# A change to a kernel

A Trainium2 kernel in Tile for eight cores. Each change is traced through the code before it is run; then its result is given, and at the end why.

## The inputs

From the reference program:

~~~python
D_MODEL = 1024
BATCH = 1
SEQ = 256
DEPTH = 2
N_MEM = 256
HEAD_DIM = 64
MIX_WIDTH = 3 * D_MODEL // 4
MIX_HEADS = MIX_WIDTH // HEAD_DIM
MEM_WIDTH = D_MODEL - MIX_WIDTH
MEM_HEADS = 4
MEM_HEAD_DIM = MEM_WIDTH // MEM_HEADS
DECAY_LORA = 64
AAA_LORA = 64
GATE_LORA = 128
LORA_TOTAL = DECAY_LORA + AAA_LORA + GATE_LORA
RWKV_COLS = 3 * MIX_WIDTH + LORA_TOTAL
CHUNK = 128
GMLP_GROUPS = MIX_HEADS
D_FF = 11 * D_MODEL // 4
N_EXPERTS = 8
TOP_K = 2
N_A = (DEPTH + 1) // 2
N_B = DEPTH // 2
RMS_EPS = 1e-6
GN_EPS = 64e-5
LN_EPS = 1e-5
kernel_name = "hybrid_rwkv7_gmlp_memxattn_moe"
_drawn_inputs = setup_float32
def setup_float32(seed: int = 0) -> dict:
    key = jax.random.key(0)
    ks = iter(jax.random.split(key, 40))
    nrm = lambda shape, scale: jax.random.normal(next(ks), shape, jnp.float32) * scale
    gain = lambda shape: 1.0 + nrm(shape, 0.02)
    d = D_MODEL
    return {
        "x": nrm((BATCH, SEQ, d), 1.0),
        "mem": nrm((BATCH, N_MEM, d), 1.0),
        "mem_norm_g": gain((d,)),
        "norm1_g": gain((DEPTH, d)),
        "w_kv_mem": nrm((DEPTH, d, 2 * MEM_WIDTH), d ** -0.5),
        "w_out": nrm((DEPTH, d, d), d ** -0.5),
        "norm2_g": gain((DEPTH, d)),
        "rwkv_w_in": nrm((N_A, d, RWKV_COLS + MEM_WIDTH), d ** -0.5),
        "rwkv_mu": jax.random.uniform(next(ks), (N_A, RWKV_COLS), jnp.float32, 0.0, 1.0),
        "rwkv_w0": jax.random.uniform(next(ks), (N_A, MIX_WIDTH), jnp.float32, -5.0, -0.5),
        "rwkv_w2": nrm((N_A, DECAY_LORA, MIX_WIDTH), 0.5 * DECAY_LORA ** -0.5),
        "rwkv_a0": nrm((N_A, MIX_WIDTH), 0.1),
        "rwkv_a2": nrm((N_A, AAA_LORA, MIX_WIDTH), AAA_LORA ** -0.5),
        "rwkv_g2": nrm((N_A, GATE_LORA, MIX_WIDTH), GATE_LORA ** -0.5),
        "rwkv_k_k": 0.85 + nrm((N_A, MIX_WIDTH), 0.05),
        "rwkv_k_a": 1.0 + nrm((N_A, MIX_WIDTH), 0.05),
        "rwkv_r_k": nrm((N_A, MIX_HEADS, HEAD_DIM), 0.1),
        "rwkv_lnx_w": gain((N_A, MIX_WIDTH)),
        "rwkv_lnx_b": nrm((N_A, MIX_WIDTH), 0.02),
        "ffn_w_gu": nrm((N_A, d, 2 * D_FF), d ** -0.5),
        "ffn_w_down": nrm((N_A, D_FF, d), D_FF ** -0.5),
        "gmlp_w_in": nrm((N_B, d, 2 * MIX_WIDTH + MEM_WIDTH), d ** -0.5),
        "gmlp_v_ln_g": gain((N_B, MIX_WIDTH)),
        "gmlp_v_ln_b": nrm((N_B, MIX_WIDTH), 0.02),
        "gmlp_w_s": nrm((N_B, GMLP_GROUPS, CHUNK, CHUNK), 0.5 * CHUNK ** -0.5),
        "gmlp_b_s": 1.0 + nrm((N_B, GMLP_GROUPS, CHUNK), 0.02),
        "moe_router": nrm((N_B, d, N_EXPERTS), d ** -0.5),
        "moe_w_gu": nrm((N_B, N_EXPERTS, d, 2 * D_FF), d ** -0.5),
        "moe_w_down": nrm((N_B, N_EXPERTS, D_FF, d), D_FF ** -0.5),
        "final_norm_g": gain((d,)),
    }
def setup_float32(seed=0):
    import zlib
    import numpy as np
    out = dict(_drawn_inputs(seed))
    spreads = {}
    factors = {'mem_norm_g': 3.955,
     'gmlp_v_ln_g': 78.681,
     'gmlp_v_ln_b': 64.0,
     'final_norm_g': 25.167,
     'rwkv_lnx_w': 9.791,
     'rwkv_lnx_b': 9.857,
     'gmlp_b_s': 24.333,
     'norm2_g': 4.217}
    for name, (base, spread) in spreads.items():
        noise = np.random.default_rng([zlib.crc32(name.encode()), seed]).standard_normal(out[name].shape)
        drawn = base * np.exp(spread * noise) if base else spread * noise
        out[name] = __import__('jax').numpy.asarray(drawn.astype(out[name].dtype))
    for name, factor in factors.items():
        out[name] = (out[name] * factor).astype(out[name].dtype)
    return out
def setup_inputs():
    return {k: jnp.asarray(v).astype(jnp.bfloat16) for k, v in setup_float32(0).items()}
~~~

## The kernel

This version passes the check below. Parts that the changes do not touch are left out, as marked.

~~~python
import math
import concourse.bass as bass
from concourse import mybir
from concourse.kernels.custom_comms import mesh
A = mybir.AluOpType
AF = mybir.ActivationFunctionType
BF = mybir.dt.bfloat16
F32 = mybir.dt.float32
FR = mybir.dt.float32r
FH = mybir.dt.float16
AX = mybir.AxisListType
RG = [list(range(8))]
ALL = ("core_a", "core_b", "hbm")
CW = math.exp(-0.5)
def input_shard_spec():
    return {
        "w_out": (None, None, ALL),
        "ffn_w_down": (None, None, ALL),
        "moe_w_gu": (None, ALL, None, None),
        "moe_w_down": (None, ALL, None, None),
    }
def kernel(tc, ins, outs):
# ... lines 23 to 29 left out
    th_v = pid_v % 2
    pid_a = act.partition_id()
    rp_a = pid_a % 6
    EN = mybir.EngineType
    DI = mybir.DependencyInfo(mybir.DependencyClass.Sync, mybir.DependencyReason.DATA)
    with tc.sbuf_pool(name="sb", bufs=1) as sb, tc.psum_pool(name="pp", bufs=5) as pp, tc.manual_schedule(
        engines={EN.Activation, EN.SP}
    ):
        cur = [sb]
        cmB = tc.sbuf_pool(name="sbB", bufs=1)
        B = cmB.__enter__()
        def S(shape, dt, name, tag=None, pool=None):
            return (pool or cur[0]).tile(shape, dt, name=name, tag=tag or name)
        def P(name, dt=F32, tag="ps"):
            n = 512 if dt in (F32, FR) else 1024
            if tag == "ps":
                return pp.tile([128, n], dt, name=name, tag="ps")
            return pp.tile([128, n], dt, name=name, tag=tag, bufs=2 if tag == "pm" else 1)
        def mm(out, lhsT, rhs, start=True, stop=True):
            return pe.matmul(out, lhsT=lhsT, rhs=rhs, start=start, stop=stop, skip_group_check=True)
        def after(inst, *others):
            for o in others:
                tc.add_manual_dep(inst.ins, o.ins.name, DI, reason="pace")
            return inst
# ... lines 54 to 56 left out
        def aff(out, in_, pattern, base, cm, op, fill=0.0):
            pool.affine_select(out=out, in_=in_, pattern=pattern, base=base, channel_multiplier=cm, compare_op=op, fill=fill)
# ... lines 59 to 65 left out
        wv = S([128, 8, 2, 128], BF, "wv", pool=B)
# ... lines 67 to 69 left out
        pw = P("pw", tag="pw")
        def warm(n, *insts, w=512):
            for _ in range(n):
                i = mm(pw[:, 0:w], wrm[:, 0:128], wrm[:, 0:w])
                if insts:
                    after(i, *insts)
# ... lines 76 to 89 left out
        win45 = S([128, 8, 256], BF, "win45", pool=B)
        sp.dma_start(out=win45[:], in_=wsrc[:, :, 2304:2560])
        sp.dma_start(out=rowsA[3:5, :], in_=ins["rwkv_mu"][0, 2304:2560].rearrange("(j c) -> j c", j=2))
        win = [S([128, 8, 128], BF, "win%d" % i, tag="win%d" % i, pool=B) for i in range(3)]
# ... lines 94 to 96 left out
        def winload(j):
            sp.dma_start(out=win[j][:], in_=wsrc[:, :, bass.ds(rp * 128 + 768 * j, 128)])
        for i, nm in enumerate(["rwkv_w0", "rwkv_a0", "rwkv_k_k", "rwkv_k_a"]):
# ... lines 100 to 103 left out
        wq0 = S([128, 8, 64], BF, "wq0", pool=B)
        wk = S([128, 8, 2, 64], BF, "wk", pool=B)
# ... lines 106 to 116 left out
        for i, nm in enumerate(["rwkv_lnx_w", "rwkv_lnx_b"]):
# ... lines 118 to 121 left out
        for i, nm in enumerate(["gmlp_v_ln_g", "gmlp_v_ln_b"]):
# ... lines 123 to 146 left out
        def load_mgu(i):
            j, h = i // 2, i % 2
            sl = slice(2816 * h + 256 * j, 2816 * h + 256 * j + 256)
            t = mgu[h, j] = S([128, 8, 256], BF, "mgu%d_%d" % (h, j), tag="mg%d" % i, pool=sb)
            return sp.dma_start(out=t[:], in_=mgs[:, :, sl])
        def load_wdn():
            for r in range(8):
                sp.dma_start(out=wdn[:, r, 0:2, :], in_=dsrc[r, 0:256].rearrange("(j p) c -> p j c", p=128))
            sp.dma_start(out=wdn[0:96, :, 2, :], in_=dsrc[:, 256:352].rearrange("r p c -> p r c"))
        def load_l1():
            for j in (1, 0):
                sp.dma_start(out=gw[:, :, j, :].bitcast(BF), in_=gwsrc[:, :, bass.ds(rp * 128 + 768 * j, 128)])
            sp.dma_start(out=wq1[:].bitcast(BF), in_=gwsrc[:, :, bass.ds(hq * 64 + 1536, 64)])
            sp.dma_start(out=ws_sb[:], in_=ins["gmlp_w_s"][0].rearrange("g t s -> t g s")[:, bass.ds(rp * 2, 2), :])
            sp.dma_start(out=bs_sb[:], in_=ins["gmlp_b_s"][0, bass.ds(rp * 2, 2), :])
            sp.dma_start(out=rt_sb[:], in_=ins["moe_router"][0, bass.ds(pid * 128, 128), :])
            sp.dma_start(out=wo[:, 1], in_=wosrc[1])
# ... lines 164 to 166 left out
        def prefetch(n, *insts):
            for _ in range(n):
                if nmg[0] < lim[0]:
                    d = load_mgu(nmg[0])
                    nmg[0] += 1
                    if insts:
                        after(d, *insts)
# ... lines 174 to 184 left out
        maskA = S([128, 4, 128], BF, "maskA", pool=B)
        maskB = S([128, 4, 128], BF, "maskB", pool=B)
        bdr = S([128, 128], FR, "bdr")
# ... lines 188 to 190 left out
        rst = S([128, 256], F32, "rst", pool=B)
# ... lines 192 to 214 left out
        cols = {}
        def mkcol(nm, rows, n, tag, *deps):
            pr = P("pr" + nm, BF, tag=tag)
            after(pe.transpose(pr[:, 0:n], rows[:], ident[0:n, 0:n]), *deps)
            c = S([128, n], F32, "col" + nm, pool=sb)
            dve.tensor_copy(out=c[:], in_=pr[:, 0:n])
            return c
        colG = mkcol("G", rowsG, 16, "pm")
        colA = colB = colC = None
        def C(i):
            if i < 16:
                return colG[:, i : i + 1]
            if 48 <= i < 53:
                return colA[:, i - 48 : i - 47]
            if 53 <= i < 57:
                return colB[:, i - 53 : i - 52]
            if 57 <= i < 60:
                return colC[:, i - 22 : i - 21]
            if i < 48:
                return colC[:, i - 16 : i - 15]
            return colC[:, i - 28 : i - 27]
        c1 = S([128, 16], F32, "c1")
        D = lambda i: c1[:, i : i + 1]
        cur[0] = B
        cmF = tc.manual_schedule(engines={EN.PE, EN.DVE, EN.Pool})
        cmF.__enter__()
        nT = S([128, 8, 256], FH, "nT")
        sx = S([128, 2], F32, "sx")
        pm = S([128, 5, 256], F32, "pm")
        xjk = pm[:, 0:2, :].rearrange("p a t -> p (a t)").bitcast(BF)
        i_nt = []
        for a in range(2):
            act.activation(xjk, x_sb[:, a, :], AF.Square, accum_out=sx[:, a : a + 1])
        def xT(a, k0, kn, eng):
            px_ = P("pxt", BF)
            ts = slice(a * 128, a * 128 + 128)
            for k in range(kn):
                pe.transpose(px_[:, k * 128 : k * 128 + 128], x_sb[:, a, (k0 + k) * 128 : (k0 + k) * 128 + 128], ident[:])
            if eng is dve:
                i_nt.append(dve.tensor_mul(
                    out=nT[:, k0 : k0 + kn, ts], in0=px_[:, 0 : kn * 128].rearrange("p (k t) -> p k t", t=128),
                    in1=colG[:, k0 : k0 + kn].unsqueeze(2).to_broadcast([128, kn, 128])))
            else:
                for k in range(kn):
                    act.activation(nT[:, k0 + k, ts], px_[:, k * 128 : k * 128 + 128], AF.Copy, scale=colG[:, k0 + k : k0 + k + 1])
        onesr = S([128, 128], FR, "onesr", pool=sb)
        def rsq_cols(src, nm):
            a_ = S([128, 2], F32, nm + "a")
            dve.tensor_scalar(out=a_[:], in0=src, scalar1=1.0 / 1024, scalar2=1e-6, op0=A.mult, op1=A.add)
            b_ = S([128, 2], F32, nm + "b")
            pool.tensor_tensor(out=b_[:], in0=a_[:], in1=mhalf[:], op=A.pow)
            return b_
        def bcast_cols(b_, nm, tag):
            dg = S([128, 2, 128], FR, nm + "dg", tag="n_dg")
            for a in range(2):
                dve.tensor_scalar(out=dg[:, a, :], in0=ident[:], scalar1=b_[:, a : a + 1], scalar2=None, op0=A.mult)
            p_ = P(nm + "p", tag=tag)
            mm(p_[:, 0:256], onesr[:], dg[:].rearrange("p a t -> p (a t)"))
            o = S([128, 256], F32, nm + "o", pool=sb if nm == "rsm" else None)
            act.copy(out=o[:], in_=p_[:, 0:256])
            return o
        xT(0, 0, 8, dve)
        dve.tensor_copy(out=onesr[:], in_=onesb[:])
        xT(1, 0, 4, act)
        xT(1, 4, 4, dve)
        warm(5, i_nt[0])
        rsx_b = rsq_cols(sx[:], "rsx")
        colA = mkcol("A", rowsA, 6, "pm")
        dve.tensor_scalar(out=c1[:, 0:5], in0=colA[:, 0:5], scalar1=-1.0, scalar2=1.0, op0=A.mult, op1=A.add)
        pmo = P("pmo", BF, tag="pm")
        for a in range(2):
            pe.transpose(pmo[:, a * 128 : a * 128 + 128], mo_sb[:, a, :], ident[:])
        sqo = S([128, 256], BF, "sqo")
        act.activation(sqo[:], pmo[:, 0:256], AF.Square)
        mto = S([128, 256], FH, "mto")
        act.activation(mto[:], pmo[:, 0:256], AF.Copy, scale=colA[:, 5:6])
        rsx = bcast_cols(rsx_b, "rsx", "ps")
        psm = P("psm", tag="pm")
        for a in range(2):
            mm(psm[:, a : a + 1], sqo[:, a * 128 : a * 128 + 128], onesb[:, 0:1], a == 0, True)
        stm = S([128, 2], F32, "stm")
        act.copy(out=stm[:], in_=psm[:, 0:2])
        memT = S([128, 8, 256], FH, "memT")
        stmg = S([128, 8, 2], F32, "stmg")
        def gather_part(dst, src, pattern="R p f -> S p R f"):
            mesh.tile_mesh_allgather_device(tc, dst, src, pattern, replica_groups=RG)
        with tc.collective(replica_groups=RG, shared_outs=[memT[:], stmg[:]], sems=2) as cc:
            i1 = cc.remote_dma_broadcast_einops(memT[:], mto[:], remote_sem=cc.sems[1], repeat="R p f -> S p R f")
            i2 = cc.remote_dma_broadcast_einops(stmg[:], stm[:], remote_sem=cc.sems[0], repeat="R p f -> S p R f")
            cc.wait_inc(cc.sems[1], i1, acquire=[memT[:]])
            cc.wait_inc(cc.sems[0], i2, acquire=[stmg[:]])
        r_, k_, v_, wa_, gd_ = [pm[:, i, :] for i in range(5)]
        wab = S([128, 256], FH, "wab")
        pjs, pps = {}, {}
        def proj_mm(i):
            ps = P("proj")
            for k in range(8):
                w = win[i][:, k, :] if i < 3 else win45[:, k, (i - 3) * 128 : (i - 2) * 128]
                last = mm(ps[:, 0:256], w, nT[:, k, :], k == 0, k == 7)
            pps[i] = ps
            return last
        def proj_s(i):
            ps = pps[i]
            pjs[i] = B.tile([128, 256], F32, name="pjs", tag="pjs", bufs=2)
            dve.tensor_mul(out=pjs[i][:], in0=ps[:, 0:256], in1=rsx[:])
            if i in (1, 3):
                dve.tensor_scalar(out=pm[:, i, :], in0=pjs[i][:], scalar1=D(i), scalar2=None, op0=A.mult)
            else:
                act.activation(pm[:, i, :], pjs[i][:], AF.Copy, scale=D(i))
        def proj_l(i):
            return dve.scalar_tensor_tensor(out=pm[:, i, 1:256], in0=pjs[i][:, 0:255], scalar=C(48 + i), in1=pm[:, i, 1:256], op0=A.mult, op1=A.add)
        proj_mm(3)
        proj_s(3)
        proj_l(3)
        dve.tensor_copy(out=wab[64:128, :], in_=wa_[64:128, :])
        act.activation(wab[0:64, :], wa_[0:64, :], AF.Tanh)
        proj_mm(4)
        proj_s(4)
        colB = mkcol("B", rowsB, 4, "pm")
        dve.tensor_scalar(out=c1[:, 5:9], in0=colB[:, 0:4], scalar1=0.5, scalar2=None, op0=A.mult)
        dve.tensor_scalar(out=c1[:, 9:10], in0=c1[:, 8:9], scalar1=-1.0, scalar2=1.0, op0=A.mult, op1=A.add)
        proj_l(4)
        pz = P("pz")
        mm(pz[:, 0:256], wa2[:, 0:128], wab[:])
        mm(pz[:, 256:512], wa2[:, 128:256], wab[:])
        tw = S([128, 256], F32, "tw")
        act.activation(tw[:], pz[:, 0:256], AF.Tanh, scale=0.5, bias=D(5))
        ta = S([128, 256], F32, "ta")
        act.activation(ta[:], pz[:, 256:512], AF.Tanh, scale=0.5, bias=D(6))
        tw1 = tw
        dve.tensor_scalar(out=tw1[:], in0=tw[:], scalar1=1.0, scalar2=None, op0=A.add)
        t1 = S([128, 256], F32, "t1")
        pool.tensor_scalar(out=t1[:], in0=ta[:], scalar1=D(8), scalar2=D(9), op0=A.mult, op1=A.add)
        proj_mm(1)
        tg = S([128, 256], F32, "tg")
        act.activation(tg[:], gd_, AF.Tanh, scale=0.5)
        act.preload_act_table_set("natural_log_exp_and_others")
        cum = S([128, 256], F32, "cum")
        dve.tensor_tensor_scan(out=cum[:], data0=rst[:], data1=tw1[:], initial=0.0, op0=A.mult, op1=A.add)
        proj_s(1)
        proj_l(1)
        kkr = S([128, 256], F32, "kkr", tag="kkn")
        dve.tensor_scalar(out=kkr[:], in0=k_, scalar1=C(55), scalar2=None, op0=A.mult)
        sqk = S([128, 256], FR, "sqk")
        dve.tensor_mul(out=sqk[:], in0=kkr[:], in1=kkr[:])
        cux = S([128, 256], F32, "cux", tag="gts")
        dve.tensor_sub(out=cux[:], in0=cum[:], in1=tw1[:])
        kp = S([128, 256], F32, "kp")
        pool.tensor_mul(out=kp[:], in0=t1[:], in1=k_)
        proj_mm(0)
        pk = P("pk")
        mm(pk[:, 0:256], bdr[:], sqk[:])
        rn = S([128, 256], F32, "rn")
        dve.tensor_scalar(out=rn[:], in0=pk[:, 0:256], scalar1=1e-24, scalar2=None, op0=A.max)
        i_pj = proj_mm(2)
        proj_s(0)
        proj_l(0)
        EW = S([128, 256], F32, "EW")
        EI = S([128, 256], F32, "EI")
        EX = S([128, 256], F32, "EX")
        act.activation(EI[:], cum[:], AF.Exp, scale=CW / 2)
        act.activation(EX[:], cux[:], AF.Exp, scale=-CW / 2)
        act.activation(rn[:], rn[:], AF.Ln, scale=float(2**20))
        act.activation(rn[:], rn[:], AF.Exp, scale=-0.5, bias=l10[:])
        ar = S([128, 2, 256], FR, "ar")
        al, rho = ar[:, 0, :], ar[:, 1, :]
        bn = S([128, 256], FR, "bn")
        ka = S([128, 256], FR, "ka")
        bt = S([128, 256], F32, "bt", tag="an")
        act.activation(EW[:], cum[:], AF.Exp, scale=-CW / 2)
        i_ka = dve.tensor_mul(out=ka[:], in0=kp[:], in1=EI[:])
        proj_s(2)
        kkn = kkr
        dve.tensor_mul(out=kkn[:], in0=kkr[:], in1=rn[:])
        dve.tensor_mul(out=al, in0=kkn[:], in1=EX[:])
        dve.scalar_tensor_tensor(out=bt[:], in0=ta[:], scalar=1.0, in1=kkn[:], op0=A.add, op1=A.mult)
        dve.scalar_tensor_tensor(out=bn[:], in0=bt[:], scalar=-0.5, in1=EI[:], op0=A.mult, op1=A.mult)
        i_rho = dve.tensor_mul(out=rho, in0=r_, in1=EW[:])
        prefetch(2, i_ka)
        UY = [S([128, 4, 128], FH, "UY%d" % h, tag="UY%d_0" % h) for h in range(2)]
        KR = [S([128, 4, 128], FH, "KR%d" % h) for h in range(2)]
        RK = [S([128, 2, 128], FH, "RK%d" % h) for h in range(2)]
        fl = "p i t -> p (i t)"
        for h in range(2):
            hp = slice(64 * h, 64 * h + 64)
            pu = P("pu")
            for a in range(2):
                ts = slice(a * 128, a * 128 + 128)
                mm(pu[:, a * 128 : a * 128 + 128], bn[hp, ts], al[hp, ts])
                mm(pu[:, 256 + a * 128 : 384 + a * 128], al[hp, ts], bn[hp, ts])
            dve.tensor_mul(out=UY[h][:].rearrange(fl), in0=pu[:], in1=maskA[:].rearrange(fl))
        XY = [[UY[h], S([128, 4, 128], FH, "UY%d_1" % h, tag=["win0", "win2"][h]), S([128, 4, 128], FH, "UY%d_2" % h, tag=["win1", "win45"][h])] for h in range(2)]
        def squaring(h, lev):
            nx = 1 + (lev % 2)
            xi = 0 if lev == 0 else 3 - nx
            X = XY[h][xi]
            if lev < 5:
                px = P("px")
                for a in range(2):
                    mm(px[:, a * 128 : a * 128 + 128], X[:, 2 + a, :], X[:, a, :])
                dve.tensor_copy(out=XY[h][nx][:, 0:2, :].rearrange(fl), in_=px[:, 0:256])
                if lev < 4:
                    py = P("py")
                    for a in range(2):
                        mm(py[:, a * 128 : a * 128 + 128], X[:, a, :], X[:, 2 + a, :])
                    act.copy(out=XY[h][nx][:, 2:4, :].rearrange(fl), in_=py[:, 0:256])
        squaring(0, 0)
        squaring(1, 0)
        proj_l(2)
        msum = S([128, 2], F32, "msum")
        dve.reduce_sum(out=msum[:], in_=stmg[:].rearrange("p r f -> p f r"), axis=AX.X)
        rsm_b = rsq_cols(msum[:], "rsm")
        pks = []
        for h in range(2):
            hp = slice(64 * h, 64 * h + 64)
            pkk = P("pkk")
            for a in range(2):
                ts = slice(a * 128, a * 128 + 128)
                mm(pkk[:, a * 128 : a * 128 + 128], ka[hp, ts], al[hp, ts])
                mm(pkk[:, 256 + a * 128 : 384 + a * 128], bn[hp, ts], rho[hp, ts])
            dve.tensor_mul(out=KR[h][:].rearrange(fl), in0=pkk[:], in1=maskB[:].rearrange(fl))
        tkm = S([128, 2, 3, 128], FR, "tkm")
        MT = S([128, 3, 128], FR, "MT")
        NW = S([128, 3, 128], FR, "NW")
# ... lines 439 to 441 left out
        vt = S([128, 2, 128], FH, "vt")
        kT = [S([64, 256], FH, "kT%d" % l, pool=sb) for l in range(2)]
        vm = S([128, 2, 2, 128], FH, "vm", pool=sb)
        rkf = [S([128, 256], F32, "rkf%d" % h, tag=["sqk", "t1"][h]) for h in range(2)]
        def mem_k(l, kk):
            if 0 in kk:
                kps[l] = P("pkm", tag="pm")
            for k in kk:
                mm(kps[l][0:64, 0:256], wk[:, k, l, :], memT[:, k, :], k == 0, k == 7)
            if 7 in kk:
                dve.tensor_mul(out=kT[l][:], in0=kps[l][0:64, 0:256], in1=rsm[0:64, :])
        def mem_v(a, kk):
            if a == 0 and 0 in kk:
                kps["v"] = P("pvm", tag="pm")
            for k in kk:
                mm(kps["v"][:, a * 256 : a * 256 + 256], memT[:, k, a * 128 : a * 128 + 128], wv[:, k], a == 0 and k == 0, k == 7)
            if a == 1 and 7 in kk:
                act.copy(out=vm[:].rearrange("p a l f -> p (a l f)"), in_=kps["v"][:])
        kps = {}
        for a in range(2):
            pt = P("ptk", tag="pm")
            ptv = pt[:, 0:384].rearrange("p (j c) -> p j c", j=3)
            ptvs.append(ptv)
            for j, t in enumerate((ka[:].bitcast(F32), v_, bn[:].bitcast(F32))):
                pe.transpose(ptv[:, j, :], t[:, a * 128 : a * 128 + 128], identf[:])
            act.copy(out=vt[:, a, :], in_=ptv[:, 1, :])
            act.copy(out=tkm[:, a], in_=ptv)
        prk = []
        for h in range(2):
            hp = slice(64 * h, 64 * h + 64)
            p_ = P("prk")
            prk.append(p_)
            for a in range(2):
                ts = slice(a * 128, a * 128 + 128)
                mm(p_[:, a * 128 : a * 128 + 128], ka[hp, ts], rho[hp, ts])
            act.copy(out=rkf[h][:], in_=p_[:, 0:256])
            pool.tensor_mul(out=RK[h][:].rearrange(fl), in0=rkf[h][:], in1=maskB[:, 2:4, :].rearrange(fl))
        pR = [pp.tile([128, 2, 2, 64], F32, name="pR%d" % h, tag="ps") for h in range(2)]
        RF = S([128, 2, 2, 2, 64], FR, "RF")
        Rh = [[S([128, 2, 2, 64], FH, "R%d_%d" % (h, i)) for i in range(2)] for h in range(2)]
        for h in range(2):
            hc = slice(64 * h, 64 * h + 64)
            for a in range(2):
                mm(pR[h][:, a, 0, :], al[:, a * 128 : a * 128 + 128], idenr[:, hc], a == 0, True)
            for a in range(2):
                mm(pR[h][:, a, 1, :], KR[h][:, a, :], vt[:, a, hc], False, True)
        def q_proj(l, src, wq, rsf=None):
            pq = P("pq", tag="pm")
            for k in range(8):
                mm(pq[0:64, 0:256], wq[:, k, :], src[:, k, :], k == 0, k == 7)
            qT = S([64, 128], FH, "qT%d" % l)
            sl = bass.ds(th_v * 128, 128)
            if rsf is None:
                dve.tensor_copy(out=qT[:], in_=pq[0:64, sl])
            else:
                dve.tensor_mul(out=qT[:], in0=pq[0:64, sl], in1=rsf[0:64, sl])
            return qT
        def attention_(l, qT, sc, res):
            pss = P("pss", tag="pm")
            mm(pss[:, 0:256], qT[:], kT[l][:])
            mx = S([128, 2], F32, "mx%d" % l)
            dve.reduce_max(out=mx[:, 0:1], in_=pss[:, 0:256], axis=AX.X)
            if sc is None:
                dve.tensor_scalar(out=mx[:, 1:2], in0=mx[:, 0:1], scalar1=-0.125, scalar2=None, op0=A.mult)
            else:
                dve.tensor_scalar(out=mx[:, 1:2], in0=mx[:, 0:1], scalar1=sc, scalar2=-1.0, op0=A.mult, op1=A.mult)
            yield
            pe_ = S([128, 256], F32, "pe%d" % l, tag="g3" if l else "kkn")
            sm = S([128, 2], F32, "sm%d" % l)
            act.activation(pe_[:], pss[:, 0:256], AF.Exp, scale=0.125 if sc is None else sc, bias=mx[:, 1:2], accum_out=sm[:, 0:1])
            dve.reciprocal(out=sm[:, 1:2], in_=sm[:, 0:1])
            pn = S([128, 256], FH, "pn%d" % l)
            dve.scalar_tensor_tensor(out=pn[:], in0=pe_[:], scalar=sm[:, 1:2], in1=rsm[:], op0=A.mult, op1=A.mult)
            yield
            ptp = P("ptp", FH, tag="pm")
            for a in range(2):
                pe.transpose(ptp[:, a * 128 : a * 128 + 128], pn[:, a * 128 : a * 128 + 128], idenh[:])
            pT = S([128, 256], FH, "pT%d" % l)
            dve.tensor_copy(out=pT[:], in_=ptp[:, 0:256])
            yield
            po = P("po", tag="pm")
            for a in range(2):
                mm(po[:, 0:128], vm[:, a, l, :], pT[:, a * 128 : a * 128 + 128], a == 0, a == 1)
            ot = S([128, 128], FH, "ot%d" % l)
            act.activation(ot[:], po[:, 0:128], AF.Copy, scale=1.0 / 64)
            res.append(ot)
            yield
        def attention(*args):
            res = []
            for _ in attention_(*args, res):
                pass
            return res[0]
        res0 = []
        sg = S([128, 256], FH, "sg")
        bo = S([128, 256], FR, "bo", tag="an")
        gts = S([128, 256], F32, "gts")
        pbs = S([128, 256], F32, "pbs", tag="EI")
        G1 = S([128, 256], F32, "G1")
        G2 = S([128, 256], F32, "G2")
        att0 = None
        for lev in range(6):
            nx = 1 + (lev % 2)
            xi = 0 if lev == 0 else 3 - nx
            def update(h):
                R = Rh[h][lev % 2]
                for a in range(2):
                    i = mm(pR[h][:, a].rearrange("p i k -> p (i k)"), XY[h][xi][:, a, :], R[:, a].rearrange("p i k -> p (i k)"), False, True)
                if lev < 5:
                    if h == 0:
                        dve.tensor_copy(out=Rh[h][(lev + 1) % 2][:], in_=pR[h][:])
                    else:
                        act.copy(out=Rh[h][(lev + 1) % 2][:], in_=pR[h][:])
                return i
            if lev == 0:
                dve.tensor_copy(out=Rh[0][0][:], in_=pR[0][:])
                act.copy(out=Rh[1][0][:], in_=pR[1][:])
                update(0)
                i_lev = update(1)
                rsm = bcast_cols(rsm_b, "rsm", "pm")
                qT0 = q_proj(0, nT, wq0, rsx)
                mem_k(0, range(8))
                colC = mkcol("C", rowsC, 38, "pm")
                pool.tensor_scalar(out=sg[:], in0=tg[:], scalar1=0.5, scalar2=0.5, op0=A.mult, op1=A.add)
                pool.tensor_scalar(out=bo[:], in0=r_, scalar1=C(57), scalar2=None, op0=A.mult)
                pool.tensor_mul(out=bo[:], in0=bo[:], in1=kp[:])
            else:
                for h in range(2):
                    squaring(h, lev)
                    i_lev = update(h)
                if lev == 1:
                    att0 = attention_(0, qT0, None, res0)
                    next(att0)
                    mem_v(0, range(8))
                elif lev == 2:
                    mem_v(1, range(8))
                    next(att0)
                elif lev == 3:
                    pg = P("pg")
                    mm(pg[:, 0:256], g2[:], sg[:])
                    next(att0)
                    act.activation(gts[:], pg[:, 0:256], AF.Copy, scale=1.0 / 64)
                elif lev == 4:
                    mem_k(1, range(8))
                    next(att0)
                    ot0 = res0[0]
                    og0 = S([128, 8, 128], FH, "og0", pool=sb)
                    gather_part(og0[:], ot0[:])
                    pool.tensor_scalar(out=G1[:], in0=gts[:], scalar1=C(58), scalar2=None, op0=A.mult)
                elif lev == 5:
                    pb = P("pb")
                    mm(pb[:, 0:256], bdr[:], bo[:])
                    act.copy(out=pbs[:], in_=pb[:, 0:256])
                    pool.tensor_mul(out=G2[:], in0=pbs[:], in1=v_)
                    pool.tensor_scalar(out=G2[:], in0=G2[:], scalar1=C(59), scalar2=None, op0=A.add)
                    pool.tensor_mul(out=G2[:], in0=G2[:], in1=gts[:])
            prefetch(1, i_lev)
        cmF.__exit__(None, None, None)
        RH = S([128, 2, 2, 2, 64], FH, "RH")
        dve.tensor_copy(out=RF[:, :, :, 0, :], in_=pR[0][:])
        i_rf = act.copy(out=RF[:, :, :, 1, :], in_=pR[1][:])
        act.copy(out=RH[:, :, :, 0, :], in_=pR[0][:])
        dve.tensor_copy(out=RH[:, :, :, 1, :], in_=pR[1][:])
        prefetch(2, i_rf)
        Wc = lambda c: EW[:, 64 * c + 63 : 64 * c + 64]
        Zb = [None] * 4
        for c in range(3):
            a, cp = c // 2, slice(64 * (c % 2), 64 * (c % 2) + 64)
            pM = P("pM")
            mm(pM[:, 128:256], tkm[cp, a, 0, :], tkm[cp, a, 1, :], True, False)
            mm(pM[:, 128:256], tkm[cp, a, 2, :], RF[cp, a, 1].rearrange("p h k -> p (h k)"), False, True)
            if c:
                pM2 = P("pM2", tag="pm")
                mm(pM2[:, 0:128], RF[cp, a, 0].rearrange("p h k -> p (h k)"), tkm[cp, a, 2, :])
            for h in range(2):
                hp, hc = slice(64 * h, 64 * h + 64), slice(128 + 64 * h, 192 + 64 * h)
                act.activation(NW[hp, c, 64 * h : 64 * h + 64], pM[hp, hc], AF.Copy, scale=EW[hp, 64 * c + 63 : 64 * c + 64])
            if c:
                for h in range(2):
                    hp = slice(64 * h, 64 * h + 64)
                    dve.tensor_add(out=MT[hp, c, hp], in0=pM2[hp, hp], in1=identf[hp, hp])
            if c == 0:
# ... lines 623 to 651 left out
        act.copy(out=yb[:], in_=pY[:, 0:256])
# ... lines 653 to 666 left out
        for k in range(8):
# ... lines 668 to 670 left out
            else:
                after(dve.tensor_scalar(out=w, in0=w.bitcast(BF), scalar1=C(16 + k), scalar2=None, op0=A.mult), i_mix)
        def out_proj(l, mg, og, res, res16, nm):
            po = P("pop")
            for r in range(8):
# ... lines 676 to 687 left out
            return xn, xb, i
        def squares(xg, nm):
            sq = S([128, 8, 256], BF, nm + "_sq", tag="g3")
            for k in range(8):
                if k % 2 == 0:
                    act.activation(sq[:, k, :], xg[:, k, :], AF.Square)
                else:
                    dve.tensor_mul(out=sq[:, k, :], in0=xg[:, k, :], in1=xg[:, k, :])
            return sq
# ... lines 697 to 710 left out
        def mdn_alloc(i, kn, tg_):
            t = mdn[i] = S([128, kn, 1024], BF, "mdn%d" % i, tag=tg_)
            for q in range(0, kn, 2):
                mdq.append((t, 8 * i, q))
        def prefetch_d(n, *insts):
            for _ in range(n):
                if mdq:
                    t, k0, q = mdq.pop(0)
                    after(sp.dma_start(out=t[:, q : q + 2, :], in_=mds[:, k0 + q : k0 + q + 2, :]), *insts)
        def prefetch_any(n, *insts):
            for _ in range(n):
                if nmg[0] < 22:
                    prefetch(1, *insts)
                else:
                    prefetch_d(1, *insts)
        FT = [(0, 128), (128, 128), (256, 96)]
# ... lines 727 to 732 left out
        for j, (f0, fn) in enumerate(FT):
            pf = pp.tile([128, 2, 256], F32, name="pf", tag="ps")
# ... lines 735 to 750 left out
        for j, (f0, fn) in enumerate(FT):
            gu = gus[j]
            dve.tensor_mul(out=gu[0:fn], in0=fps[j][0:fn], in1=rs1[0:fn, :].unsqueeze(1).to_broadcast([fn, 2, 256]))
            sl = CP.tile([128, 256], F32, name="sl", tag="sm_", bufs=2)
# ... lines 755 to 779 left out
        warm(5, dve.scalar_tensor_tensor(out=x2b[:], in0=pd[:, 0:256], scalar=4.0, in1=x116[:], op0=A.mult, op1=A.add))
# ... lines 781 to 895 left out
        act.copy(out=x3t[:].rearrange("p a c -> p (a c)"), in_=px3[:, 0:256])
# ... lines 897 to 971 left out
        ST = S([128, 256], BF, "ST")
# ... lines 973 to 978 left out
        dve.reduce_sum(out=gs[:], in_=pgs[:, 0:2], axis=AX.X)
# ... lines 980 to 993 left out
        for j2 in range(11):
            pge = pp.tile([128, 2, 2, 128], F32, name="pge", tag="ps")
# ... lines 996 to 999 left out
            sm_ = CP.tile([128, 2, 128], F32, name="sm_", tag="sm_", bufs=2)
# ... lines 1001 to 1011 left out
        for q in range(2):
# ... lines 1013 to 1020 left out
            for c2 in range(2 * q, 2 * q + 2):
                pcm = pp.tile([128, 2, 8, 32], F32, name="pcm", tag="ps")
# ... lines 1023 to 1031 left out
        with tc.If(nsel > 128):
# ... lines 1033 to 1057 left out
            for j2 in range(11):
                pge = pp.tile([128, 2, 2, 128], F32, name="pge2", tag="ps")
# ... lines 1060 to 1063 left out
                sm_ = CP.tile([128, 2, 128], F32, name="sm2_", tag="sm_", bufs=2)
# ... lines 1065 to 1074 left out
            for c2 in range(4):
                pcm = pp.tile([128, 2, 8, 32], F32, name="pcm2", tag="ps")
# ... lines 1077 to 1107 left out
~~~

## The check

Each version is built for the chip and then run in the instruction-level simulator with its race detector on. The run must end, and the outputs must be finite and agree with the reference within bounds. A version can fail by a data race, a semaphore race, a deadlock, NaN or inf, wrong values, a read of memory that it has not written, or a refusal by the build. The simulator fills memory that was never written with NaN and refuses most reads of bytes that still belong to an earlier tile. Tile gives a tile its slot at its first write; tiles of one tag take their slots in the order in which the code first writes them, while other ready work may be reordered; a deadlock over slots is found when the kernel is built.

## Change 1, to the kernel above

~~~diff
--- before.py
+++ after.py
@@ -258,6 +258,15 @@
                 for k in range(kn):
                     act.activation(nT[:, k0 + k, ts], px_[:, k * 128 : k * 128 + 128], AF.Copy, scale=colG[:, k0 + k : k0 + k + 1])
         onesr = S([128, 128], FR, "onesr", pool=sb)
+        pjs, pps = {}, {}
+        def proj_mm(i, kk=range(8)):
+            if 0 in kk:
+                pps[i] = P("proj")
+            ps = pps[i]
+            for k in kk:
+                w = win[i][:, k, :] if i < 3 else win45[:, k, (i - 3) * 128 : (i - 2) * 128]
+                last = mm(ps[:, 0:256], w, nT[:, k, :], k == 0, k == 7)
+            return last
         def rsq_cols(src, nm):
             a_ = S([128, 2], F32, nm + "a")
             dve.tensor_scalar(out=a_[:], in0=src, scalar1=1.0 / 1024, scalar2=1e-6, op0=A.mult, op1=A.add)
@@ -268,17 +277,21 @@
             dg = S([128, 2, 128], FR, nm + "dg", tag="n_dg")
             for a in range(2):
                 dve.tensor_scalar(out=dg[:, a, :], in0=ident[:], scalar1=b_[:, a : a + 1], scalar2=None, op0=A.mult)
+            if nm == "rsx":
+                proj_mm(3, range(4))
             p_ = P(nm + "p", tag=tag)
             mm(p_[:, 0:256], onesr[:], dg[:].rearrange("p a t -> p (a t)"))
+            if nm == "rsx":
+                proj_mm(3, range(4, 8))
             o = S([128, 256], F32, nm + "o", pool=sb if nm == "rsm" else None)
             act.copy(out=o[:], in_=p_[:, 0:256])
             return o
         xT(0, 0, 8, dve)
         dve.tensor_copy(out=onesr[:], in_=onesb[:])
         xT(1, 0, 4, act)
+        rsx_b = rsq_cols(sx[:], "rsx")
         xT(1, 4, 4, dve)
-        warm(5, i_nt[0])
-        rsx_b = rsq_cols(sx[:], "rsx")
+        warm(7, i_nt[0])
         colA = mkcol("A", rowsA, 6, "pm")
         dve.tensor_scalar(out=c1[:, 0:5], in0=colA[:, 0:5], scalar1=-1.0, scalar2=1.0, op0=A.mult, op1=A.add)
         pmo = P("pmo", BF, tag="pm")
@@ -305,14 +318,6 @@
             cc.wait_inc(cc.sems[0], i2, acquire=[stmg[:]])
         r_, k_, v_, wa_, gd_ = [pm[:, i, :] for i in range(5)]
         wab = S([128, 256], FH, "wab")
-        pjs, pps = {}, {}
-        def proj_mm(i):
-            ps = P("proj")
-            for k in range(8):
-                w = win[i][:, k, :] if i < 3 else win45[:, k, (i - 3) * 128 : (i - 2) * 128]
-                last = mm(ps[:, 0:256], w, nT[:, k, :], k == 0, k == 7)
-            pps[i] = ps
-            return last
         def proj_s(i):
             ps = pps[i]
             pjs[i] = B.tile([128, 256], F32, name="pjs", tag="pjs", bufs=2)
@@ -323,20 +328,24 @@
                 act.activation(pm[:, i, :], pjs[i][:], AF.Copy, scale=D(i))
         def proj_l(i):
             return dve.scalar_tensor_tensor(out=pm[:, i, 1:256], in0=pjs[i][:, 0:255], scalar=C(48 + i), in1=pm[:, i, 1:256], op0=A.mult, op1=A.add)
-        proj_mm(3)
         proj_s(3)
         proj_l(3)
         dve.tensor_copy(out=wab[64:128, :], in_=wa_[64:128, :])
         act.activation(wab[0:64, :], wa_[0:64, :], AF.Tanh)
-        proj_mm(4)
-        proj_s(4)
+        proj_mm(1)
+        proj_s(1)
+        proj_l(1)
+        kkr = S([128, 256], F32, "kkr", tag="kkn")
         colB = mkcol("B", rowsB, 4, "pm")
+        dve.tensor_scalar(out=kkr[:], in0=k_, scalar1=C(55), scalar2=None, op0=A.mult)
         dve.tensor_scalar(out=c1[:, 5:9], in0=colB[:, 0:4], scalar1=0.5, scalar2=None, op0=A.mult)
         dve.tensor_scalar(out=c1[:, 9:10], in0=c1[:, 8:9], scalar1=-1.0, scalar2=1.0, op0=A.mult, op1=A.add)
-        proj_l(4)
+        sqk = S([128, 256], FR, "sqk")
+        dve.tensor_mul(out=sqk[:], in0=kkr[:], in1=kkr[:])
         pz = P("pz")
         mm(pz[:, 0:256], wa2[:, 0:128], wab[:])
         mm(pz[:, 256:512], wa2[:, 128:256], wab[:])
+        proj_mm(4)
         tw = S([128, 256], F32, "tw")
         act.activation(tw[:], pz[:, 0:256], AF.Tanh, scale=0.5, bias=D(5))
         ta = S([128, 256], F32, "ta")
@@ -345,64 +354,83 @@
         dve.tensor_scalar(out=tw1[:], in0=tw[:], scalar1=1.0, scalar2=None, op0=A.add)
         t1 = S([128, 256], F32, "t1")
         pool.tensor_scalar(out=t1[:], in0=ta[:], scalar1=D(8), scalar2=D(9), op0=A.mult, op1=A.add)
-        proj_mm(1)
+        proj_s(4)
+        cum = S([128, 256], F32, "cum")
+        dve.tensor_tensor_scan(out=cum[:], data0=rst[:], data1=tw1[:], initial=0.0, op0=A.mult, op1=A.add)
+        proj_l(4)
         tg = S([128, 256], F32, "tg")
         act.activation(tg[:], gd_, AF.Tanh, scale=0.5)
         act.preload_act_table_set("natural_log_exp_and_others")
-        cum = S([128, 256], F32, "cum")
-        dve.tensor_tensor_scan(out=cum[:], data0=rst[:], data1=tw1[:], initial=0.0, op0=A.mult, op1=A.add)
-        proj_s(1)
-        proj_l(1)
-        kkr = S([128, 256], F32, "kkr", tag="kkn")
-        dve.tensor_scalar(out=kkr[:], in0=k_, scalar1=C(55), scalar2=None, op0=A.mult)
-        sqk = S([128, 256], FR, "sqk")
-        dve.tensor_mul(out=sqk[:], in0=kkr[:], in1=kkr[:])
-        cux = S([128, 256], F32, "cux", tag="gts")
-        dve.tensor_sub(out=cux[:], in0=cum[:], in1=tw1[:])
         kp = S([128, 256], F32, "kp")
         pool.tensor_mul(out=kp[:], in0=t1[:], in1=k_)
-        proj_mm(0)
         pk = P("pk")
         mm(pk[:, 0:256], bdr[:], sqk[:])
         rn = S([128, 256], F32, "rn")
         dve.tensor_scalar(out=rn[:], in0=pk[:, 0:256], scalar1=1e-24, scalar2=None, op0=A.max)
-        i_pj = proj_mm(2)
-        proj_s(0)
-        proj_l(0)
+        cux = S([128, 256], F32, "cux", tag="gts")
+        dve.tensor_sub(out=cux[:], in0=cum[:], in1=tw1[:])
         EW = S([128, 256], F32, "EW")
         EI = S([128, 256], F32, "EI")
         EX = S([128, 256], F32, "EX")
-        act.activation(EI[:], cum[:], AF.Exp, scale=CW / 2)
-        act.activation(EX[:], cux[:], AF.Exp, scale=-CW / 2)
         act.activation(rn[:], rn[:], AF.Ln, scale=float(2**20))
         act.activation(rn[:], rn[:], AF.Exp, scale=-0.5, bias=l10[:])
+        act.activation(EX[:], cux[:], AF.Exp, scale=-CW / 2)
+        act.activation(EI[:], cum[:], AF.Exp, scale=CW / 2)
+        proj_mm(0)
+        proj_s(0)
+        act.activation(EW[:], cum[:], AF.Exp, scale=-CW / 2)
         ar = S([128, 2, 256], FR, "ar")
         al, rho = ar[:, 0, :], ar[:, 1, :]
         bn = S([128, 256], FR, "bn")
         ka = S([128, 256], FR, "ka")
         bt = S([128, 256], F32, "bt", tag="an")
-        act.activation(EW[:], cum[:], AF.Exp, scale=-CW / 2)
-        i_ka = dve.tensor_mul(out=ka[:], in0=kp[:], in1=EI[:])
-        proj_s(2)
         kkn = kkr
         dve.tensor_mul(out=kkn[:], in0=kkr[:], in1=rn[:])
         dve.tensor_mul(out=al, in0=kkn[:], in1=EX[:])
         dve.scalar_tensor_tensor(out=bt[:], in0=ta[:], scalar=1.0, in1=kkn[:], op0=A.add, op1=A.mult)
         dve.scalar_tensor_tensor(out=bn[:], in0=bt[:], scalar=-0.5, in1=EI[:], op0=A.mult, op1=A.mult)
+        i_ka = dve.tensor_mul(out=ka[:], in0=kp[:], in1=EI[:])
+        proj_l(0)
         i_rho = dve.tensor_mul(out=rho, in0=r_, in1=EW[:])
         prefetch(2, i_ka)
+        i_pj = proj_mm(2)
+        msum = S([128, 2], F32, "msum")
+        dve.reduce_sum(out=msum[:], in_=stmg[:].rearrange("p r f -> p f r"), axis=AX.X)
+        rsm_b = rsq_cols(msum[:], "rsm")
         UY = [S([128, 4, 128], FH, "UY%d" % h, tag="UY%d_0" % h) for h in range(2)]
         KR = [S([128, 4, 128], FH, "KR%d" % h) for h in range(2)]
         RK = [S([128, 2, 128], FH, "RK%d" % h) for h in range(2)]
         fl = "p i t -> p (i t)"
+        pus, pkks, kps = [], [], {}
+        def q_proj(l, src, wq, rsf=None):
+            pq = P("pq", tag="pm")
+            for k in range(8):
+                mm(pq[0:64, 0:256], wq[:, k, :], src[:, k, :], k == 0, k == 7)
+            qT = S([64, 128], FH, "qT%d" % l)
+            sl = bass.ds(th_v * 128, 128)
+            if rsf is None:
+                dve.tensor_copy(out=qT[:], in_=pq[0:64, sl])
+            else:
+                dve.tensor_mul(out=qT[:], in0=pq[0:64, sl], in1=rsf[0:64, sl])
+            return qT
+        qT0 = q_proj(0, nT, wq0, rsx)
+        kps["k"] = P("pkm", tag="pm")
         for h in range(2):
             hp = slice(64 * h, 64 * h + 64)
-            pu = P("pu")
+            pus.append(P("pu"))
             for a in range(2):
                 ts = slice(a * 128, a * 128 + 128)
-                mm(pu[:, a * 128 : a * 128 + 128], bn[hp, ts], al[hp, ts])
-                mm(pu[:, 256 + a * 128 : 384 + a * 128], al[hp, ts], bn[hp, ts])
-            dve.tensor_mul(out=UY[h][:].rearrange(fl), in0=pu[:], in1=maskA[:].rearrange(fl))
+                mm(pus[h][:, a * 128 : a * 128 + 128], bn[hp, ts], al[hp, ts])
+                mm(pus[h][:, 256 + a * 128 : 384 + a * 128], al[hp, ts], bn[hp, ts])
+            for k in range(8):
+                mm(kps["k"][0:64, h * 256 : h * 256 + 256], wk[:, k, h, :], memT[:, k, :], h == 0 and k == 0, k == 7)
+        for h in range(2):
+            hp = slice(64 * h, 64 * h + 64)
+            pkks.append(P("pkk"))
+            for a in range(2):
+                ts = slice(a * 128, a * 128 + 128)
+                mm(pkks[h][:, a * 128 : a * 128 + 128], ka[hp, ts], al[hp, ts])
+                mm(pkks[h][:, 256 + a * 128 : 384 + a * 128], bn[hp, ts], rho[hp, ts])
         XY = [[UY[h], S([128, 4, 128], FH, "UY%d_1" % h, tag=["win0", "win2"][h]), S([128, 4, 128], FH, "UY%d_2" % h, tag=["win1", "win45"][h])] for h in range(2)]
         def squaring(h, lev):
             nx = 1 + (lev % 2)
@@ -418,21 +446,15 @@
                     for a in range(2):
                         mm(py[:, a * 128 : a * 128 + 128], X[:, a, :], X[:, 2 + a, :])
                     act.copy(out=XY[h][nx][:, 2:4, :].rearrange(fl), in_=py[:, 0:256])
+        dve.tensor_mul(out=UY[0][:].rearrange(fl), in0=pus[0][:], in1=maskA[:].rearrange(fl))
         squaring(0, 0)
+        dve.tensor_mul(out=UY[1][:].rearrange(fl), in0=pus[1][:], in1=maskA[:].rearrange(fl))
         squaring(1, 0)
+        dve.tensor_mul(out=KR[0][:].rearrange(fl), in0=pkks[0][:], in1=maskB[:].rearrange(fl))
+        proj_s(2)
+        dve.tensor_mul(out=KR[1][:].rearrange(fl), in0=pkks[1][:], in1=maskB[:].rearrange(fl))
         proj_l(2)
-        msum = S([128, 2], F32, "msum")
-        dve.reduce_sum(out=msum[:], in_=stmg[:].rearrange("p r f -> p f r"), axis=AX.X)
-        rsm_b = rsq_cols(msum[:], "rsm")
-        pks = []
-        for h in range(2):
-            hp = slice(64 * h, 64 * h + 64)
-            pkk = P("pkk")
-            for a in range(2):
-                ts = slice(a * 128, a * 128 + 128)
-                mm(pkk[:, a * 128 : a * 128 + 128], ka[hp, ts], al[hp, ts])
-                mm(pkk[:, 256 + a * 128 : 384 + a * 128], bn[hp, ts], rho[hp, ts])
-            dve.tensor_mul(out=KR[h][:].rearrange(fl), in0=pkk[:], in1=maskB[:].rearrange(fl))
+        rsm = bcast_cols(rsm_b, "rsm", "ps")
         tkm = S([128, 2, 3, 128], FR, "tkm")
         MT = S([128, 3, 128], FR, "MT")
         NW = S([128, 3, 128], FR, "NW")
@@ -443,21 +465,12 @@
         kT = [S([64, 256], FH, "kT%d" % l, pool=sb) for l in range(2)]
         vm = S([128, 2, 2, 128], FH, "vm", pool=sb)
         rkf = [S([128, 256], F32, "rkf%d" % h, tag=["sqk", "t1"][h]) for h in range(2)]
-        def mem_k(l, kk):
-            if 0 in kk:
-                kps[l] = P("pkm", tag="pm")
-            for k in kk:
-                mm(kps[l][0:64, 0:256], wk[:, k, l, :], memT[:, k, :], k == 0, k == 7)
-            if 7 in kk:
-                dve.tensor_mul(out=kT[l][:], in0=kps[l][0:64, 0:256], in1=rsm[0:64, :])
-        def mem_v(a, kk):
-            if a == 0 and 0 in kk:
-                kps["v"] = P("pvm", tag="pm")
-            for k in kk:
-                mm(kps["v"][:, a * 256 : a * 256 + 256], memT[:, k, a * 128 : a * 128 + 128], wv[:, k], a == 0 and k == 0, k == 7)
-            if a == 1 and 7 in kk:
-                act.copy(out=vm[:].rearrange("p a l f -> p (a l f)"), in_=kps["v"][:])
-        kps = {}
+        pvm = P("pvm", tag="pm")
+        for a in range(2):
+            for k in range(8):
+                mm(pvm[:, a * 256 : a * 256 + 256], memT[:, k, a * 128 : a * 128 + 128], wv[:, k], a == 0 and k == 0, k == 7)
+        for l in range(2):
+            dve.tensor_mul(out=kT[l][:], in0=kps["k"][0:64, l * 256 : l * 256 + 256], in1=rsm[0:64, :])
         for a in range(2):
             pt = P("ptk", tag="pm")
             ptv = pt[:, 0:384].rearrange("p (j c) -> p j c", j=3)
@@ -466,6 +479,7 @@
                 pe.transpose(ptv[:, j, :], t[:, a * 128 : a * 128 + 128], identf[:])
             act.copy(out=vt[:, a, :], in_=ptv[:, 1, :])
             act.copy(out=tkm[:, a], in_=ptv)
+        act.copy(out=vm[:].rearrange("p a l f -> p (a l f)"), in_=pvm[:])
         prk = []
         for h in range(2):
             hp = slice(64 * h, 64 * h + 64)
@@ -485,20 +499,10 @@
                 mm(pR[h][:, a, 0, :], al[:, a * 128 : a * 128 + 128], idenr[:, hc], a == 0, True)
             for a in range(2):
                 mm(pR[h][:, a, 1, :], KR[h][:, a, :], vt[:, a, hc], False, True)
-        def q_proj(l, src, wq, rsf=None):
-            pq = P("pq", tag="pm")
-            for k in range(8):
-                mm(pq[0:64, 0:256], wq[:, k, :], src[:, k, :], k == 0, k == 7)
-            qT = S([64, 128], FH, "qT%d" % l)
-            sl = bass.ds(th_v * 128, 128)
-            if rsf is None:
-                dve.tensor_copy(out=qT[:], in_=pq[0:64, sl])
-            else:
-                dve.tensor_mul(out=qT[:], in0=pq[0:64, sl], in1=rsf[0:64, sl])
-            return qT
         def attention_(l, qT, sc, res):
             pss = P("pss", tag="pm")
             mm(pss[:, 0:256], qT[:], kT[l][:])
+            yield
             mx = S([128, 2], F32, "mx%d" % l)
             dve.reduce_max(out=mx[:, 0:1], in_=pss[:, 0:256], axis=AX.X)
             if sc is None:
@@ -509,6 +513,7 @@
             pe_ = S([128, 256], F32, "pe%d" % l, tag="g3" if l else "kkn")
             sm = S([128, 2], F32, "sm%d" % l)
             act.activation(pe_[:], pss[:, 0:256], AF.Exp, scale=0.125 if sc is None else sc, bias=mx[:, 1:2], accum_out=sm[:, 0:1])
+            yield
             dve.reciprocal(out=sm[:, 1:2], in_=sm[:, 0:1])
             pn = S([128, 256], FH, "pn%d" % l)
             dve.scalar_tensor_tensor(out=pn[:], in0=pe_[:], scalar=sm[:, 1:2], in1=rsm[:], op0=A.mult, op1=A.mult)
@@ -516,12 +521,14 @@
             ptp = P("ptp", FH, tag="pm")
             for a in range(2):
                 pe.transpose(ptp[:, a * 128 : a * 128 + 128], pn[:, a * 128 : a * 128 + 128], idenh[:])
+            yield
             pT = S([128, 256], FH, "pT%d" % l)
             dve.tensor_copy(out=pT[:], in_=ptp[:, 0:256])
             yield
             po = P("po", tag="pm")
             for a in range(2):
                 mm(po[:, 0:128], vm[:, a, l, :], pT[:, a * 128 : a * 128 + 128], a == 0, a == 1)
+            yield
             ot = S([128, 128], FH, "ot%d" % l)
             act.activation(ot[:], po[:, 0:128], AF.Copy, scale=1.0 / 64)
             res.append(ot)
@@ -557,39 +564,31 @@
                 act.copy(out=Rh[1][0][:], in_=pR[1][:])
                 update(0)
                 i_lev = update(1)
-                rsm = bcast_cols(rsm_b, "rsm", "pm")
-                qT0 = q_proj(0, nT, wq0, rsx)
-                mem_k(0, range(8))
                 colC = mkcol("C", rowsC, 38, "pm")
                 pool.tensor_scalar(out=sg[:], in0=tg[:], scalar1=0.5, scalar2=0.5, op0=A.mult, op1=A.add)
                 pool.tensor_scalar(out=bo[:], in0=r_, scalar1=C(57), scalar2=None, op0=A.mult)
                 pool.tensor_mul(out=bo[:], in0=bo[:], in1=kp[:])
+                att0 = attention_(0, qT0, None, res0)
+                next(att0)
             else:
                 for h in range(2):
                     squaring(h, lev)
+                    if lev < 5:
+                        next(att0, None)
                     i_lev = update(h)
-                if lev == 1:
-                    att0 = attention_(0, qT0, None, res0)
-                    next(att0)
-                    mem_v(0, range(8))
-                elif lev == 2:
-                    mem_v(1, range(8))
-                    next(att0)
-                elif lev == 3:
+                if lev == 3:
                     pg = P("pg")
                     mm(pg[:, 0:256], g2[:], sg[:])
-                    next(att0)
+                    pb = P("pb", tag="pw")
+                    mm(pb[:, 0:256], bdr[:], bo[:])
+                elif lev == 4:
+                    next(att0, None)
                     act.activation(gts[:], pg[:, 0:256], AF.Copy, scale=1.0 / 64)
-                elif lev == 4:
-                    mem_k(1, range(8))
-                    next(att0)
                     ot0 = res0[0]
                     og0 = S([128, 8, 128], FH, "og0", pool=sb)
                     gather_part(og0[:], ot0[:])
                     pool.tensor_scalar(out=G1[:], in0=gts[:], scalar1=C(58), scalar2=None, op0=A.mult)
                 elif lev == 5:
-                    pb = P("pb")
-                    mm(pb[:, 0:256], bdr[:], bo[:])
                     act.copy(out=pbs[:], in_=pb[:, 0:256])
                     pool.tensor_mul(out=G2[:], in0=pbs[:], in1=v_)
                     pool.tensor_scalar(out=G2[:], in0=G2[:], scalar1=C(59), scalar2=None, op0=A.add)
~~~

### Trace

1. The hunks, in order.
 - H1 moves `proj_mm` up, adds `kk`, and takes the "ps" bank only if `0 in kk`.
 - H2 splits `proj_mm(3)` around the rsx broadcast, moves `rsq_cols(sx)` before the third `xT`, and makes the warm count 7.
 - H3 removes the old `proj_mm`.
 - H4 reorders the projections to 3, 1, 4, 0, 2 (buffers pjs, pm, kkr, sqk, c1).
 - H5 reorders cum, cux, the Exp/Ln activations, kkn, al, bn and ka. It moves `rsm_b`, `q_proj` and the memory keys up, with one bank `kps["k"]` (tag "pm") for both layers, and holds pu and pkk in lists.
 - H6 interleaves the UY/KR masks with squaring; `rsm` now uses "ps".
 - H7 puts `pvm` and the kT writes before ptk, and the vm copy after.
 - H8 gives `attention_` more yields.
 - H9 steps the generator inside the level loop and gives `pb` the tag "pw" at level 3.

2. H1/H2. Is `nT` complete when `proj_mm(3, range(4))` reads k 0..3? All three `xT` calls stand before it, so the tracked reads wait for their writers. The first call has 0 in kk and takes a bank; the second has kk 4..7 and reuses `pps[3]`, with start at k=0 only. The interposed `rsxp` matmul goes to another "ps" tile. Live "ps" tiles are at most three pxt, proj and rsxp, which is 5 of 5. The early `rsq_cols` reads `sx`, written by the two Square activations above. Closed.

3. H4. pjs has two slots, written in the order 3, 1, 4, 0, 2. Slot reuse: pjs[4] needs the end of `proj_l(3)`, pjs[0] the end of `proj_l(1)`, pjs[2] the end of `proj_l(4)`. Each stands earlier in DVE code order than the write that needs it. `kkr` reads `C(55)`, which is colB column 2, and `colB = mkcol(...)` precedes that read. `D(8)` and `D(9)` are written before `t1`. `tw1` feeds cum and then cux, both after its write. Nothing is read before it is written.

4. H5, tags. `pe_0` shares "kkn" with kkr, whose last read is the `bt` line, long before level 1. `rkf` shares "sqk" and "t1", whose last reads are `pk` and `kp`. UY tags sit on win0, win2, win1 and win45. The first overlay of win2 is in `squaring(1, 0)`, after `i_pj = proj_mm(2)` in PE order, and win0 is last read by `proj_mm(0)`. Closed by those positions.

5. H5, accumulation in `kps["k"]`. h=0 writes columns 0:256 with start at k=0; h=1 writes columns 256:512 with no start. The Trainium skill's PSUM page says a starting matmul clears the bits of the whole bank over the quadrants it writes, and a non-starting one overwrites where the bit is clear. Both write partitions 0:64. The columns are disjoint and h=0 has finished, so k=0 of h=1 overwrites and k=1..7 add. The same holds for `pvm`. Values are right.

6. H5/H6, five "ps" banks. Can proj(2), pu0, pu1, pkk0 and pkk1 fill all five and lock px? DVE runs UY[0] first, which needs only pu0 and maskA; that frees pu0 for px0. The px0 copy frees a bank for py0. The UY[1] mul frees pu1; KR[0] and `proj_s(2)` free more. rsmp comes later still. The UY[0] read needs no matmul that waits behind px. No cycle.

7. H6/H7, two "pm" banks. pq goes first, released by the qT0 multiply (needs rsx); then pkm; then pvm takes pq's bank. ptk0 needs pkm released, so the kT multiplies need `rsm`. The rsm matmul stands before `pvm` in PE order and its bank is "ps"; the ACT copy of rsm precedes the ptk copies. ptk1 takes the bank that ptk0's copies free. prC and pss follow once ptk1 and pvm are read. No cycle.

8. H8/H9, generator count. Level 0 stops after the pss matmul. Level 1 runs mx, then pe_. Level 2 runs pn, then ptp. Level 3 runs pT, then po. Level 4, h=0, appends `ot`; h=1 ends the generator and the default None absorbs it, as does the extra `next(att0, None)`. `res0[0]` therefore exists when read. `pg` spans levels 3 to 4: pR0, pR1, pg, px and py make 5 banks, and the px and py reads do not depend on pg. Closed.

9. H9, `pb = P("pb", tag="pw")`. `P` gives a tag other than "ps" or "pm" `bufs=1`, so "pw" has one bank. That bank already belongs to `pw = P("pw", tag="pw")`, written by `warm(7, i_nt[0])`. Is pw finished by level 3? `warm` is a closure that always writes `pw[:, 0:w]`, and a later printed line calls it: `warm(5, dve.scalar_tensor_tensor(out=x2b[:], in0=pd[:, 0:256], ... in1=x116[:] ...))`. Unless an unseen line rebinds `pw`, those five matmuls are accessors of pw, and the tile is released only after all its accessors.

10. Following that: pb's first write, `mm(pb[:, 0:256], bdr[:], bo[:])`, waits for the release of pw. The release waits for the x2b warm matmuls. Those stand later in code on PE, and PE is in a manual schedule here (`engines={EN.PE, EN.DVE, EN.Pool}`), so they cannot be hoisted ahead of pb.

11. Is there also a data cycle, without the PE order? pb goes to `pbs`, then `G2`, the gated mix output, and the layer result. The x2b instruction sits in the later feed-forward stage, and each warm carries an explicit dependency on it through `after(i, *insts)`. The link from G2 to x116 runs through lines left out (partly left out: out_proj), but step 10's order on PE is enough. In the version before, `pb` was `P("pb")` on "ps", so nothing else printed took the "pw" slot. Lines left out could rebind `pw`; no printed line does.

12. Remaining check on pb as an operand: an FR matmul into an F32 PSUM bank, read by ACT at level 5, as before. Legal apart from the slot.

13. Weighing. Steps 2 to 8 close. The one fault is the single "pw" slot: pb's first write needs the bank of a tile that is still used later, and that use comes after pb. It does not depend on timing and would be met when slots are assigned, as a cycle over slots at build. The remaining doubt is an unseen rebinding of `pw`. The forecast is a deadlock.

Verdict before the run: it deadlocks (chance of passing: 10 in 100).

### Result

The version deadlocked.

~~~text
concourse.bass_interp.DeadlockException: Deadlock detected!
Tile pb_736 (needed by I-737, InstMatmult from kernel.py::49) is waiting for a slot of tag 'pw' of pool 'pp' (bufs=1); all of that tag's slots are held by pw_125.
If the tiles on a line above must be live at the same time, raise bufs= for their tag or give some of them another tag.
Core 0, ins I-741, InstMatmult from kernel.py::49 deadlocked waiting for instruction I-737, InstMatmult from kernel.py::49 to start in instruction I-741
Core 0, ins I-742, InstMatmult from kernel.py::49 deadlocked waiting for instruction I-741, InstMatmult from kernel.py::49 to start in instruction I-742
Core 0, ins I-743, InstTensorCopy from kernel.py::443 deadlocked waiting for instruction I-742, InstMatmult from kernel.py::49 to complete in instruction I-743
Core 0, ins I-743, InstTensorCopy from kernel.py::443 deadlocked waiting for instruction I-741, InstMatmult from kernel.py::49 to complete in instruction I-743
Core 0, ins I-748, InstTensorCopy from kernel.py::558 deadlocked waiting for instruction I-746, InstMatmult from kernel.py::49 to complete in instruction I-748
Core 0, ins I-748, InstTensorCopy from kernel.py::558 deadlocked waiting for instruction I-747, InstMatmult from kernel.py::49 to complete in instruction I-748
Core 0, ins I-748, InstTensorCopy from kernel.py::558 deadlocked waiting for instruction I-743, InstTensorCopy from kernel.py::443 to start in instruction I-748
Core 0, ins I-750, InstMatmult from kernel.py::49 deadlocked waiting for instruction I-741, InstMatmult from concourse/k
~~~

## Trying a fix

Step 9 found this fault, with step 10's PE order: pb_736, first written by I-737, waits for the one 'pw' slot (bufs=1) held by pw_125. The lines from I-741 follow from it. A slot free by level 3 is needed; the two "pm" banks leave "ps" alone.

~~~diff
--- before.py
+++ after.py
@@ -580,5 +580,5 @@
                     pg = P("pg")
                     mm(pg[:, 0:256], g2[:], sg[:])
-                    pb = P("pb", tag="pw")
+                    pb = P("pb", tag="pm")
                     mm(pb[:, 0:256], bdr[:], bo[:])
                 elif lev == 4:
~~~

At level 3, `po` is the newest "pm" tile and `ptp` the one before; the `pT` copy, earlier in DVE order, frees ptp's bank for `pb`. The level 5 copy to `pbs` frees it again before `pM2` needs a bank, and `po` is read at level 4. Both "pm" tiles fit, and no read of `pb` waits for a later matmul. The remaining risk is a race or wrong value that the deadlock hid, perhaps in lines left out. Chance of passing: 85 in 100.

The patched version passed the check.

The run confirms that `pb` on "pm" passes; the patched version was not run on a chip. The patch cures the fault and keeps the matmul at level 3, giving up only the separate bank: one of two "pm" banks is held until level 5. The try's "no read of `pb` waits for a later matmul" is false: ACT is in a manual schedule, and the copy to `pbs` stands behind ACT's level 4 copy of `pR[1]`, whose matmuls come after `pb` on PE. This is harmless, since those matmuls need no "pm" bank. The try also leans on "step 10's PE order", but `cmF.__exit__(None, None, None)` ends that PE schedule before the `x2b` warm matmuls; no printed line extends it to them.

## Why change 1 failed

The rule that decides the case is Tile's: a slot is released only after all accessors of its tile, however far apart in the code they stand. The matmuls of the later `warm(5, ...)` are accessors of `pw` and wait for `x2b` by an explicit dependency; that `x2b` in turn needs `pb` is likely, as part of that path is left out. Before the change, `pb = P("pb")` used the five "ps" slots.

On a chip. The build stops while the instructions are being ordered, so no program exists and nothing reaches a chip.

The trace in hindsight. The forecast was right, and step 9 decided it: one "pw" slot, already held by `pw`, with a later `warm(5, ...)` still to write it. The passing patched version, which changes only the tag of `pb`, bears that out.

Step 10 overreaches: "so they cannot be hoisted ahead of pb" is drawn from the schedule over PE, DVE and Pool, but `cmF.__exit__(None, None, None)` stands before the `x2b` warm matmuls, so that block does not cover them. Step 11's "step 10's order on PE is enough" rests on it. What holds the warm matmuls back is their explicit dependency on `x2b`, whose link to `pb` is partly in left-out lines, as step 11 itself says.

The first result answers the open doubt of steps 9 and 11 as far as it bears on `pb`: whether or not an unseen line rebinds `pw`, the old tile `pw_125` still held the slot. The passing run showed no second fault behind the first.

To carry over. When a tile is moved to another PSUM tag, read that tag's `bufs` and find every later use of the tile already holding the slot, including uses hidden in a closure such as `warm`; a one-slot tag whose holder is used again by work that cannot run before the new tile's first write cannot serve it.
